# Gated recurrent mixing layer followed by a top-two mixture of experts

A Trainium2 kernel in Tile, and a series of changes to it. Each change is traced through the code, then its result is given.

The kernel mixes 1024 tokens in two halves of 512, routes every token to two of 32 experts, and combines the expert outputs with a final normalisation. Expert weights stream through a ring of `RA` = 17 raw buffers that `load` fills, on SP for nearly all of them; `piece` splits half a raw buffer into a `hi` tile (ACT) and a `lo` tile (DVE), and `mm3` multiplies with both on PE. A dynamic loop `tc.For_i(0, nov, 1)` handles overflow slots first, and then an unrolled loop runs `gate_up`, `glu`, `htrans` and `down` for each expert. Pool gathers token rows by `src` and scatters results by `dst`. Tracked tile accesses give the semaphores, a tile's slot is freed once all its accessors have run, and `manual_schedule` holds the named engines to the written order.

## The inputs

The reference program's inputs, by name, type and shape:

~~~text
x: float32 [1, 1024, 1024]
g_mix: float32 [1, 1024]
w_in: float32 [1, 1024, 4616]
b_if: float32 [1, 8]
conv_q: float32 [1, 4, 512]
conv_k: float32 [1, 4, 512]
g_head: float32 [1, 512]
w_pool: float32 [1, 4, 128, 128]
pool_scale: float32 [1, 512]
w_br_a: float32 [1, 512, 1024]
w_br_b: float32 [1, 512, 1024]
w_out: float32 [1, 1024, 1024]
g_ffn: float32 [1, 1024]
w_rg: float32 [1, 1024, 4]
b_rg: float32 [1, 4]
w_re: float32 [1, 1024, 32]
b_re: float32 [1, 32]
w_e_gate: float32 [1, 32, 1024, 512]
w_e_up: float32 [1, 32, 1024, 512]
w_e_down: float32 [1, 32, 512, 1024]
g_final: float32 [1024]
~~~

## The kernel

This version passes the check below. Parts that the changes do not touch are left out, as marked.

~~~python
from collections import deque
from contextlib import ExitStack
import concourse.bass as bass
import concourse.tile as tile
from concourse import mybir
from concourse.bass import ds
from concourse.masks import make_identity
from concourse._compat import with_exitstack
F32 = mybir.dt.float32
F32R = mybir.dt.float32r
BF = mybir.dt.bfloat16
I32 = mybir.dt.int32
U32 = mybir.dt.uint32
AF = mybir.ActivationFunctionType
OP = mybir.AluOpType
AX = mybir.AxisListType
P = 128
S = 1024
D = 1024
KT = D // P
TT = S // P
HS = 512
TH = HS // P
DP = 512
H = 4
DH = 128
NE = 32
NG = 4
EG = 8
FE = 512
EPS = 1e-6
BIG = 65536.0
NEG = -1.0e30
C_U, C_Q, C_K, C_V, C_O, C_I, C_F, C_GA, C_GB = 0, 512, 1024, 1536, 2048, 2560, 2564, 2568, 3592
# ... lines 35 to 39 left out
):
    nc = tc.nc
    dbg = dbg or (lambda name, ap: None)
    PSUM = bass.MemoryType.PSUM
# ... lines 44 to 48 left out
    cp = ctx.enter_context(tc.tile_pool(name="cp", bufs=1))
    dram = ctx.enter_context(tc.tile_pool(name="dram", bufs=1, space=bass.MemoryType.DRAM))
    xtd = dram.tile([S, D], F32, name="xtd")
    x1d = dram.tile([HS, D], F32, name="x1d")
    yd = dram.tile([2 * S, D], F32, name="yd")
    def bcast(row, n):
        return bass.AP(tensor=row.tensor, offset=row.offset, ap=[[0, P], [1, n]])
    identf = cp.tile([P, P], F32, name="identf")
    iotaf = cp.tile([P, P], F32, name="iotaf")
    pcol = cp.tile([P, 1], F32, name="pcol")
    onesf = cp.tile([P, NE], F32, name="onesf")
    gates = cp.tile([P, TT, 2], F32, name="gates")
    eids = cp.tile([P, TT, 2], F32, name="eids")
    ranks = cp.tile([P, TT, 2], F32, name="ranks")
    src = cp.tile([P, NE], I32, name="src")
    dst = cp.tile([P, NE], I32, name="dst")
    nov_i = cp.tile([1, 1], I32, name="nov_i")
    dn = ctx.enter_context(ExitStack())
    cd = dn.enter_context(tc.tile_pool(name="cd", bufs=1))
    sm = dn.enter_context(tc.tile_pool(name="sm", bufs=2))
    wp = dn.enter_context(tc.tile_pool(name="wp", bufs=2))
    bxs = ctx.enter_context(ExitStack())
    rp = ctx.enter_context(tc.tile_pool(name="rp", bufs=2, side="right"))
    b8 = ctx.enter_context(tc.tile_pool(name="b8", bufs=4, side="right"))
    bx = bxs.enter_context(tc.tile_pool(name="bx", bufs=6))
    pt = bxs.enter_context(tc.tile_pool(name="pt", bufs=1))
    phs = ctx.enter_context(ExitStack())
    ph = phs.enter_context(tc.tile_pool(name="ph", bufs=1, side="right"))
    pp = dn.enter_context(tc.tile_pool(name="pp", bufs=1, space=PSUM))
    st = {"tk": 0, "every": 4}
    def blk(shape, dt, name):
        return b8.tile(shape, dt, name=name, tag="b8")
    def bl2(shape, dt, name):
        return rp.tile(shape, dt, name=name, tag="b2")
    def blx(shape, dt, name):
        return bx.tile(shape, dt, name=name, tag="bx")
    def t2(shape, dt, name):
        return pt.tile(shape, dt, name=name, tag="t2", bufs=6)
    def t4(t, shape, name, pool=rp, tag="t4"):
        if t % 2 == 0:
            st[tag + name] = pool.tile([P, 2] + shape[1:], F32, name=f"{name}{t}", tag=tag)
        return st[tag + name][:, t % 2]
    def acc(shape, name):
        return pp.tile(shape, F32, name=name, tag="acc", bufs=4)
    def mps(shape, name):
        return pp.tile(shape, F32, name=name, tag="mps", bufs=4)
    xr = [blk([P, 2, D], F32, f"xr{t}") for t in range(2)]
    xr = [xr[t // 2][:, t % 2, :] for t in range(TH)]
    gmixb = cd.tile([P, D], F32, name="gmixb", tag="gb", bufs=2)
    raw0 = [wp.tile([P, 4, 256], F32, name=f"raw0{kh}", tag="raw", bufs=3) for kh in range(2)]
    def vo_src(n, ch, kh):
        c0 = (C_V if n == 0 else C_O) + ch * 256
        return w_in[kh * HS:(kh + 1) * HS, c0:c0 + 256].rearrange("(k p) c -> p k c", p=P)
# ... lines 102 to 108 left out
    epsc = cd.tile([P, 2], F32, name="epsc")
# ... lines 110 to 112 left out
    identb = ph.tile([P, P], BF, name="identb")
    jp = t2([P, P], I32, "jp")
    nc.gpsimd.iota(jp, pattern=[[1, P]], base=0, channel_multiplier=-1)
    maskn = ph.tile([P, P], BF, name="maskn")
    ustrict = cd.tile([P, P], BF, name="ustrict")
    onesb = cd.tile([P, P], BF, name="onesb")
# ... lines 119 to 121 left out
    pcol_i = cd.tile([P, 1], I32, name="pcol_i")
    nc.gpsimd.iota(pcol_i, pattern=[[0, 1]], base=0, channel_multiplier=1)
    gheadb = ph.tile([P, DP], F32, name="gheadb")
    chn = cd.tile([P, 44], F32, name="chn")
    chv = ph.tile([44, P], F32, name="chv")
    bi = ph.tile([H, 2], F32, name="bi")
    wr = cd.tile([P, KT, NG + NE], F32, name="wr")
    brb = cd.tile([P, NG + NE], F32, name="brb")
    def consts():
        nc.gpsimd.tensor_copy(identb, identf)
        nc.gpsimd.tensor_scalar(maskn, jp, 0.0, NEG, op0=OP.is_lt, op1=OP.mult)
        nc.gpsimd.tensor_scalar(ustrict, jp, 0.0, None, op0=OP.is_gt)
        nc.gpsimd.tensor_copy(iotaf, iota_i)
        nc.gpsimd.tensor_copy(pcol, pcol_i)
        nc.gpsimd.memset(onesf, 1.0)
        for g in range(4):
            nc.gpsimd.tensor_scalar(rcnt[:, g, :], iotaf[:, 0:16], 1.0, float(2 ** (g + 1)), op0=OP.add, op1=OP.min)
    def late_consts():
        for n, sr in ((0, conv_q), (1, conv_k)):
            nc.sync.dma_start(chv[16 * n:16 * n + 16], sr[0].rearrange("j (c p) -> (j c) p", p=P))
        nc.sync.dma_start(chv[32:36], pool_scale[0].rearrange("(c p) -> c p", p=P))
        nc.sync.dma_start(chv[36:44], g_ffn[0].rearrange("(c p) -> c p", p=P))
        nc.sync.dma_start(gheadb, bcast(g_head[0], DP))
        tpc = mps([P, 44], "tpc")
        nc.tensor.transpose(tpc, chv, identf[0:44, 0:44])
        nc.vector.tensor_scalar(chn[:, 0:32], tpc[:, 0:32], 0.5, None, op0=OP.mult)
        nc.vector.tensor_copy(chn[:, 32:44], tpc[:, 32:44])
    for n in range(2):
        nc.sync.dma_start(bi[:, n:n + 1], b_if[0, n * H:(n + 1) * H].rearrange("(h o) -> h o", o=1))
    rcnt = ph.tile([P, 4, 16], F32, name="rcnt")
    def late_consts2():
        wpl_r = t2([P, 4, P], F32, "wplr")
        nc.sync.dma_start(wpl_r, w_pool[0].rearrange("g c d -> c g d"))
        split(wpl_h, wpl_l, wpl_r)
        nc.vector.tensor_scalar(gheadb, gheadb, 0.5, None, op0=OP.mult)
        nc.vector.reciprocal(rcnt, rcnt)
    rst = ph.tile([H, P], F32, name="rst")
    nc.vector.memset(rst, 1.0)
    zhist = ph.tile([P, 8, 3], F32, name="zhist")
    nc.gpsimd.memset(zhist, 0.0)
    uhist = ph.tile([P, 4, 16], F32, name="uhist")
    nc.gpsimd.memset(uhist, 0.0)
    mprev = ph.tile([H, 1], F32, name="mprev")
    nc.gpsimd.memset(mprev, 0.0)
    ohr = cd.tile([P, TT, 2, P], BF, name="ohr")
    enc = cd.tile([P, TT, 2, 3, NE], BF, name="enc")
    nc.gpsimd.memset(enc, 0.0)
    tp1 = cd.tile([P, TT], F32, name="tp1")
    for t in range(TT):
        nc.gpsimd.memset(tp1[:, t:t + 1], float((t + 1) * P))
    prevsum = cd.tile([P, NE], BF, name="prevsum")
    nc.gpsimd.memset(prevsum, 0.0)
    def m2(shape, name):
        return ph.tile(shape, F32, name=name, tag="m2", bufs=5)
    def rsqrt(out_ap, v, shape, pool_name, fast=False, explog=False):
        y = sm.tile(shape, F32, name=pool_name + "y", tag="ny" + str(shape[1]))
        a = sm.tile(shape, F32, name=pool_name + "a", tag="na" + str(shape[1]))
        ti = sm.tile(shape, I32, name=pool_name + "i", tag="ni" + str(shape[1]))
# ... lines 180 to 193 left out
    def split(hi, lo, src):
        nc.scalar.activation(hi, src, AF.Copy)
        nc.vector.tensor_tensor(lo, src, hi.bitcast(F32), op=OP.subtract)
    def wpiece(src, shape, name, raw=None):
        if raw is None:
            raw = wp.tile([P] + shape, F32, name=name + "r", tag="raw", bufs=3)
            nc.sync.dma_start(raw, src)
        hi = wp.tile([P] + shape, F32R, name=name + "h", tag="whi", bufs=2)
        lo = wp.tile([P] + shape, F32R, name=name + "l", tag="wlo", bufs=2)
        split(hi, lo, raw)
        return hi, lo
    def wcol(w, c0, nk, name):
        return wpiece(w.rearrange("(k p) c -> p k c", p=P)[:, :, c0:c0 + P], [nk, P], name)
    wpl_h = ph.tile([P, 4, P], F32R, name="wpl_h")
    wpl_l = ph.tile([P, 4, P], F32R, name="wpl_l")
    def mm3(o, ah, al, bh, bl, first, last):
        nc.tensor.matmul(o, ah, bh, start=first, stop=False)
        nc.tensor.matmul(o, ah, bl, start=False, stop=False)
        nc.tensor.matmul(o, al, bh, start=False, stop=last)
    queue = deque()
    def bg(*items):
        queue.extend(items)
    def tick():
        st["tk"] += 1
        if queue and st["tk"] >= st["every"]:
            st["tk"] = 0
            c = queue.popleft()
            c[0](*c[1:])
    def flush():
        while queue:
            c = queue.popleft()
            c[0](*c[1:])
    man = ctx.enter_context(ExitStack())
    man.enter_context(tc.manual_schedule(engines={mybir.EngineType.PE}))
    def p0(hf, t):
        g = hf * TH + t
        if t == 0:
            if hf:
                st["gmix"] = cd.tile([P, D], F32, name="gmixb1", tag="gb", bufs=2)
# ... lines 233 to 239 left out
        else:
            xt = wp.tile([P, D], F32, name=f"x{g}", tag="raw", bufs=3)
            nc.sync.dma_start(xt, xf[g * P:(g + 1) * P])
        xn = t4(t, [P, D], f"xn{hf}")
        ss = sm.tile([P, 1], F32, name=f"ss{g}", tag="ss")
        nc.scalar.activation(xn, xt, AF.Square, accum_out=ss)
        rs = sm.tile([P, 1], F32, name=f"rs{g}", tag="rs")
# ... lines 247 to 249 left out
        else:
            r0_ = sm.tile([P, 1], F32, name=f"r0{g}", tag="ny1")
            a0 = sm.tile([P, 1], F32, name=f"a0{g}", tag="na1")
# ... lines 253 to 257 left out
            eng.scalar_tensor_tensor(rs, a0, 1.5, r0_, op0=OP.add, op1=OP.mult)
        if hf == 0 and t % 2:
            xm = blk([P, D], F32, f"xm{g}")
            nc.gpsimd.tensor_tensor(xm, xt, st["gmix"], op=OP.mult)
# ... lines 262 to 264 left out
        for i in range(2):
# ... lines 266 to 269 left out
            split(st["hh", hf][i][:, :, t * P:(t + 1) * P], st["hl", hf][i][:, :, t * P:(t + 1) * P], tp)
    def zT(hf, o, piece, mid=()):
        wh, wl = piece
        hh, hl = st["hh", hf], st["hl", hf]
        for k in range(KT):
            mm3(o, wh[:, k, :], wl[:, k, :], hh[k // 4][:, k % 4, :], hl[k // 4][:, k % 4, :], k == 0, k == KT - 1)
            tick()
            for km, c in mid:
                if km == k:
                    c[0](*c[1:])
    def u_if(hf):
        raw = ph.tile([P, KT, 8], F32, name=f"ifr{hf}", tag="ifr", bufs=1)
        nc.sync.dma_start(raw, w_in.rearrange("(k p) c -> p k c", p=P)[:, :, C_I:C_I + 8])
        ifh = wp.tile([P, KT, P], F32R, name=f"ifh{hf}", tag="whi", bufs=2)
        ifl = wp.tile([P, KT, P], F32R, name=f"ifl{hf}", tag="wlo", bufs=2)
# ... lines 285 to 305 left out
        rows = ph.tile([P, HS], F32, name=f"rows{hf}", tag="rows")
        if hf == 0:
            nc.gpsimd.memset(rows, 0.0)
        r_s = ph.tile([H, HS], F32, name=f"r_s{hf}", tag="r_s")
# ... lines 310 to 320 left out
    def u_cols(hf):
# ... lines 322 to 325 left out
        acol = ph.tile([P, TH, H], F32, name=f"acol{hf}", tag="acol")
        nc.vector.tensor_copy(acol, ctp[:, :, 0:H])
        ecol = ph.tile([P, TH, 68], F32, name=f"ecol{hf}", tag="ecol")
        nc.scalar.activation(ecol, ctp[:, :, 32:100], AF.Exp)
        wst = ph.tile([P, TH, H], F32, name=f"wst{hf}", tag="wst")
        nc.vector.tensor_scalar(wst, ecol[:, :, 64:68], DH ** -0.5, None, op0=OP.mult)
        wint = ph.tile([P, TH, H], F32, name=f"wint{hf}", tag="wint")
        nc.vector.tensor_copy(wint, ecol[:, :, 0:H])
        st["acol"], st["ecol"], st["wst"], st["wint"] = acol, ecol, wst, wint
    def u_dec(hf):
        decp = mps([P, TH * H], f"decp{hf}")
        nc.tensor.matmul(decp, identf[:, P - 1:P].to_broadcast([P, P]), st["wint"].rearrange("p c h -> p (c h)"),
                         start=True, stop=True)
        dec = ph.tile([P, TH, H], F32, name=f"dec{hf}", tag="dec")
        nc.vector.tensor_copy(dec.rearrange("p c h -> p (c h)"), decp)
        st["dec"] = dec
    def u_qk(hf, n, h):
        if n == 0 and h == 0:
            st["qk"] = [bl2([P, H, HS], F32, f"q{hf}"), bl2([P, H, HS], F32, f"k{hf}")]
        o = acc([P, HS], f"z{hf}{n}{h}")
# ... lines 346 to 352 left out
        def wj(j):
            c = 16 * n + 4 * j + h
            return chn[:, c:c + 1]
# ... lines 356 to 361 left out
    def u_vo(hf, n, ch, lead=False):
# ... lines 363 to 370 left out
        o = [acc([P, 2, 256], f"vo{hf}{n}{ch}{i}") for i in range(2)]
        def part(kh, t, piece):
            wh, wl = piece
            ts = slice(t * P, (t + 1) * P)
            for k in range(4):
                mm3(o[t // 2][:, t % 2, :], hh[kh][:, k, ts], hl[kh][:, k, ts], wh[:, k, :], wl[:, k, :],
                    kh == 0 and k == 0 and t % 2 == 0, kh == 1 and k == 3 and t % 2 == 1)
                if k % 2:
                    tick()
# ... lines 380 to 393 left out
        else:
            for kh in range(2):
                piece = wpiece(vo_src(n, ch, kh), [4, 256], f"wv{hf}{n}{ch}{kh}")
                for t in range(TH):
                    part(kh, t, piece)
        for i in range(2):
            if n == 0:
# ... lines 401 to 409 left out
    def ml_w(hf, c):
        g = hf * TH + c
        cs = slice(c * P, (c + 1) * P)
        wps = mps([P, H, P], f"wps{g}")
        nc.tensor.matmul(wps, identb, maskn[:, None, :].to_broadcast([P, H, P]), start=True, stop=False)
        for h in range(H):
            nc.tensor.matmul(wps[:, h, :], identf[0:H, h:h + 1].to_broadcast([H, P]), st["r"][:, cs],
# ... lines 417 to 421 left out
    def ml_s(hf, c):
        g = hf * TH + c
        cs = slice(c * P, (c + 1) * P)
        qT, kT = st["qk"]
        sps = mps([P, H, P], f"sps{g}")
        for h in range(H):
            nc.tensor.matmul(sps[:, h, :], kT[:, h, cs], qT[:, h, cs], start=True, stop=True)
        pm = m2([P, H, P], f"pm{g}")
        nc.vector.scalar_tensor_tensor(pm, sps, DH ** -0.5, st["wgt", c], op0=OP.mult, op1=OP.mult)
        st["pm", c] = pm
    def ml_k(hf, c):
        g = hf * TH + c
        cs = slice(c * P, (c + 1) * P)
        qT, kT = st["qk"]
        ktp = mps([P, H, P], f"ktp{g}")
        for h in range(H):
            nc.tensor.transpose(ktp[:, h, :], kT[:, h, cs], identf)
        kw = m2([P, H, P], f"kw{g}")
        nc.vector.tensor_tensor(kw, ktp, st["wst"][:, c, :][:, :, None].to_broadcast([P, H, P]), op=OP.mult)
        st["kw", c] = kw
    def ml_n(hf, c, h2):
# ... lines 443 to 450 left out
        if g:
            C_prev = st["C", g - 1]
            ep = mps([P, 2, 256], f"ep{g}{h2}")
            for i in range(2):
                h = 2 * h2 + i
                nc.tensor.matmul(ep[:, i, 0:129], qT[:, h, cs], C_prev[:, h, 0:129], start=True, stop=True)
            nc.vector.tensor_tensor(nm[:, hs2, 0:129], ep[:, :, 0:129],
                                    wint[:, c, hs2][:, :, None].to_broadcast([P, 2, 129]), op=OP.mult)
        itp = mps([P, 2, 256], f"itp{g}{h2}")
        for i in range(2):
            h = 2 * h2 + i
            nc.tensor.matmul(itp[:, i, 0:129], pm[:, h, :], v1[:, c, h, 0:129], start=True, stop=True)
        if g:
            nc.vector.tensor_tensor(nm[:, hs2, 0:129], nm[:, hs2, 0:129], itp[:, :, 0:129], op=OP.add)
        else:
            nc.vector.tensor_copy(nm[:, hs2, 0:129], itp[:, :, 0:129])
    def ml_u(hf, c, h2):
# ... lines 468 to 470 left out
        if h2 == 0:
            st["C", g] = ph.tile([P, H, 130], F32, name=f"C{g}", tag="C", bufs=2)
        C_new = st["C", g]
        cps = mps([P, 2, 256], f"cps{g}{h2}")
        for i in range(2):
            h = 2 * h2 + i
            nc.tensor.matmul(cps[:, i, 0:129], kw[:, h, :], v1[:, c, h, 0:129], start=True, stop=True)
        for i in range(2):
            h = 2 * h2 + i
# ... lines 480 to 484 left out
    def ml_h(hf, c):
        g = hf * TH + c
        nm = st["nm", c]
        sb = ph.tile([P, H, 6], F32, name=f"st{g}", tag="st", bufs=2)
        mv = ph.tile([P, H, 2], F32, name=f"mv{g}", tag="mv", bufs=2)
# ... lines 490 to 494 left out
        den = ph.tile([P, H, 1], F32, name=f"den{g}", tag="den", bufs=2)
# ... lines 496 to 498 left out
        vr = ph.tile([P, H], F32, name=f"vr{g}", tag="vr", bufs=2)
# ... lines 500 to 502 left out
        sc = ph.tile([P, H], F32, name=f"sc{g}", tag="sc", bufs=2)
# ... lines 504 to 511 left out
    def ml_c(hf, c):
        g = hf * TH + c
        cs = slice(c * P, (c + 1) * P)
        if c == 0:
            st["hmh"] = blx([P, H, HS], F32R, f"hmh{hf}")
            st["hml"] = blx([P, H, HS], F32R, f"hml{hf}")
        hps = mps([P, H, P], f"hps{g}")
        for h in range(H):
            nc.tensor.transpose(hps[:, h, :], st["hm", c][:, h, :], identf)
        split(st["hmh"][:, :, cs], st["hml"][:, :, cs], hps)
# ... lines 522 to 547 left out
    def u_po(hf, g):
        dh, dl = st["d", g]
        po = acc([P, HS], f"po{hf}{g}")
        mm3(po, wpl_h[:, g, :], wpl_l[:, g, :], dh, dl, True, True)
        psc = chn[:, 32 + g:33 + g]
        plh, pll = st["plh"], st["pll"]
        nc.scalar.activation(plh[:, g, :], po, AF.Copy, scale=psc)
        nc.vector.scalar_tensor_tensor(pll[:, g, :], po, psc, plh[:, g, :].bitcast(F32), op0=OP.mult, op1=OP.subtract)
    def branch(o, piece, j, sh, sl):
        wh, wl = piece
        for k in range(4):
            mm3(o, wh[:, k, j * P:(j + 1) * P], wl[:, k, j * P:(j + 1) * P], sh[:, k, :], sl[:, k, :], k == 0, k == 3)
            tick()
    def brpiece(w, c, name):
        return wpiece(w[:, c * 256:(c + 1) * 256].rearrange("(k p) c -> p k c", p=P), [4, 256], name)
# ... lines 563 to 594 left out
    def perm(ap):
        return ap.rearrange("p (c q k) -> p c k q", c=2, k=4)
    def p4_start(hf):
        st["gffn"] = cd.tile([P, D], F32, name=f"gffnb{hf}", tag="gb", bufs=2)
# ... lines 599 to 605 left out
        if hf:
            st["gffnp"] = cd.tile([P, D], F32, name="gffnp", tag="gb", bufs=2)
            nc.gpsimd.tensor_copy(st["gffnp"].rearrange("p (c k q) -> p c k q", c=2, k=4), perm(st["gffn"]))
            x1p = [r1.tile([P, 2, D], F32, name=f"x1{hf}{i}") for i in range(2)]
# ... lines 610 to 616 left out
        st["ssq"] = sm.tile([P, TH, 2], F32, name=f"ssq{hf}", tag="ssq", bufs=1)
    def finish(hf, t, ch, o):
        g = hf * TH + t
        x1 = st["x1", hf][t]
        xs = x1[:, ch * 512:(ch + 1) * 512]
        nc.vector.scalar_tensor_tensor(xs, o, 0.5, xs, op0=OP.mult, op1=OP.add)
        sq = sm.tile([P, 512], BF, name=f"fsq{g}{ch}", tag="fsq", bufs=1)
        nc.scalar.activation(sq, xs, AF.Square, accum_out=st["ssq"][:, t, ch:ch + 1])
        if ch == 1 and hf == 0:
            nc.sync.dma_start(x1d[g * P:(g + 1) * P], x1)
    def rt_tr(hf, t, k2):
        g = hf * TH + t
        if k2 == 0:
            if not hf:
                st["xT", t] = t4(t, [P, KT, P], f"xqT{hf}")
            elif t == 1:
                st["xT", t] = wp.tile([P, KT, P], F32, name=f"xqT{g}", tag="raw", bufs=3)
            else:
                st["xT", t] = cd.tile([P, KT, P], F32, name=f"xqT{g}", tag="gb", bufs=2)
# ... lines 636 to 639 left out
    def rt_lg(gr, t):
        hf, t0, n = gr
        if t == t0:
            st["lp", t0] = pp.tile([P, n, NG + NE], F32, name=f"lp{hf}{t0}", tag="acc", bufs=4)
        for k in range(KT):
            nc.tensor.matmul(st["lp", t0][:, t - t0, :], st["xT", t][:, k, :], wr[:, k, :], start=k == 0, stop=k == KT - 1)
    def wo_src(ch, kk):
        return w_out[kk * 256:(kk + 1) * 256, ch * 512:(ch + 1) * 512].rearrange("(k p) c -> p k c", p=P)
    def wo_piece(hf, ch, kk, n=0):
        return wpiece(wo_src(ch, kk), [2, 512], f"wo{hf}{ch}{kk}{n}")
    def wo_mm(hf, ch, kk, piece, t, first, last):
        if first:
            st["oo", t] = acc([P, 512], f"wo{hf}{ch}{t}")
        wh, wl = piece
        ts = slice(t * P, (t + 1) * P)
        for k in range(2):
            k8 = 2 * kk + k
            mm3(st["oo", t], st["mgh", k8 // 4][:, k8 % 4, ts], st["mgl", k8 // 4][:, k8 % 4, ts],
                wh[:, k, :], wl[:, k, :], first and k == 0, last and k == 1)
            if hf:
                tick()
        if last:
            finish(hf, t, ch, st["oo", t])
    def b3(ap, shape):
        return ap.to_broadcast(shape)
    def drain(*gens):
        gens = list(gens)
        while gens:
            for g in list(gens):
                if next(g, g) is g:
                    gens.remove(g)
    def rt_rs(gr):
        hf, t0, n = gr
        ssq = st["ssq"]
        rv = sm.tile([P, n], F32, name=f"frv{hf}{t0}", tag=f"frv{hf * t0}", bufs=1)
        nc.vector.tensor_tensor(rv, ssq[:, t0:t0 + n, 0], ssq[:, t0:t0 + n, 1], op=OP.add)
        nc.vector.tensor_scalar(rv, rv, 1.0 / D, EPS, op0=OP.mult, op1=OP.add)
        rs = sm.tile([P, n], F32, name=f"frs{hf}{t0}", tag=f"frs{hf * t0}", bufs=1)
        rsqrt(rs, rv, [P, n], f"fn{hf}{t0}", explog=False)
        for t in range(n):
            st["rs", t0 + t] = rs[:, t:t + 1]
# ... lines 681 to 696 left out
    def half_tile(gr, shape, dt, name):
        hf, t0, n = gr
        if t0 == 0:
            st[name] = sm.tile([P, TH] + shape, dt, name=f"{name}{hf}", tag=name, bufs=1)
        return st[name][:, t0:t0 + n]
# ... lines 702 to 752 left out
    def rt_rank_mm(gr):
        hf, t0, n = gr
        both = st["rt", t0][5]
        rp = mps([P, n, NE], f"rp{hf}{t0}")
        for t in range(n):
            nc.tensor.matmul(rp[:, t, :], onesb, prevsum, start=True, stop=False)
            for t_ in range(t):
                nc.tensor.matmul(rp[:, t, :], onesb, both[:, t_, :], start=False, stop=False)
            nc.tensor.matmul(rp[:, t, :], ustrict, both[:, t, :], start=False, stop=True)
        st["rp", t0] = rp
    def rt_enc(gr, act=False):
# ... lines 764 to 774 left out
    def rt_prev(gr):
        hf, t0, n = gr
        for t in range(n):
            nc.vector.tensor_tensor(prevsum, prevsum, st["rt", t0][5][:, t, :], op=OP.add)
            yield
# ... lines 780 to 790 left out
    def rt_xq(gr, t, pool=()):
        hf = gr[0]
        g = hf * TH + t
        xq = wp.tile([P, 2, 4, P], F32, name=f"xq{g}", tag="raw", bufs=3) if hf else t4(t, [P, 2, 4, P], f"xq{hf}")
# ... lines 795 to 808 left out
    def rt_gate(hf):
# ... lines 810 to 812 left out
        ng = sm.tile([P, n, 4], F32, name=f"ng{hf}", tag="ng", bufs=1)
        ge = sm.tile([P, n, NG], F32, name=f"ge{hf}", tag="ge", bufs=1)
# ... lines 815 to 828 left out
    RING = (("t4", 2, 0), ("b2", 1, 0), ("r0", 3, 1), ("b2", 1, 0), ("r1", 6, 1), ("b8", 4, 2))
    ring = [(tag, pool) for tag, n, pool in RING for _ in range(n)]
    RA = len(ring)
    raws = {}
    order = []
    for e in range(NE + 1):
        if e < NE:
            order += [(e, c) for c in range(4)]
        if e:
            order += [(e - 1, 4), (e - 1, 5)]
    where = {ec: n for n, ec in enumerate(order)}
    def rawslot(n, shape, name):
        tag, pool = ring[n % RA]
        pool = rp if pool == 0 else b8 if pool == 2 else r0 if tag == "r0" else r1
        return pool.tile(shape, F32, name=name, tag=tag, bufs=2 if pool is rp else dict((a, b) for a, b, _ in RING)[tag])
    def load(n, q=nc.sync):
        e, c = order[n]
        if c < 4:
            w = w_gate if c < 2 else w_up
            srcap = w[e, (c % 2) * 512:(c % 2) * 512 + 512, :].rearrange("(p k) f -> p k f", k=4)
            raws[n] = raws.get(n) or rawslot(n, [P, 4, FE], f"rw{n}")
        else:
            srcap = w_down[e, (c - 4) * 256:(c - 4) * 256 + 256, :].rearrange("(p k) f -> p k f", k=2)
            raws[n] = raws.get(n) or rawslot(n, [P, 4, FE], f"rw{n}")
        dst_ = raws[n] if c < 4 else raws[n].rearrange("p a b -> p (a b)").rearrange("p (a b) -> p a b", a=2)
        q.dma_start(dst_, srcap)
    def run(*calls):
        for c in calls:
            c[0](*c[1:])
    for hf in range(2):
# ... lines 859 to 863 left out
        if hf == 0:
            u_vo(0, 0, 0, True)
            consts()
            run(vo[1])
# ... lines 868 to 874 left out
            def rank0():
                rt_rank_mm(gr)
                rt_enc(gr)
                drain(rt_rank(gr))
                drain(rt_prev(gr))
# ... lines 880 to 903 left out
        for c in range(KT):
            u_gb(hf, c)
            if hf:
                if c == 0:
                    phs.close()
                    r0 = ctx.enter_context(tc.tile_pool(name="r0", bufs=1, side="right", reuse_waits="tile"))
                    load(0)
                    load(1)
                elif c <= 3:
                    load(c + 2)
                elif c == 5:
                    load(2)
        if hf:
            bxs.close()
            r1 = ctx.enter_context(tc.tile_pool(name="r1", bufs=1, side="right", reuse_waits="tile"))
        p4_start(hf)
        for ch in range(2):
            pcs = []
            for kk in range(4):
                pcs.append(wo_piece(hf, ch, kk))
                for t in range(TH - hf * ch):
                    wo_mm(hf, ch, kk, pcs[kk], t, kk == 0, kk == 3)
                if hf == 0 and kk % 2 == 0:
                    p0(1, 2 * ch + kk // 2)
                if hf and 4 * ch + kk < 7:
                    load(6 + 4 * ch + kk, nc.scalar)
    ga_, gc_, gb_ = (1, 0, 2), (1, 2, 1), (1, 3, 1)
    t = TH - 1
    wo_mm(1, 1, 2, pcs[2], t, True, False)
    wo_mm(1, 1, 3, pcs[3], t, False, False)
    rt_rs((1, 0, 3))
    pcs[0] = wo_piece(1, 1, 0, 1)
    pcs[1] = wo_piece(1, 1, 1, 1)
    load(13)
    load(14)
    st["f1"] = sm.tile([P, 6], F32, name="f1", tag="f1", bufs=1)
    st["ssq0"] = st["f1"][:, 0:1]
    nc.vector.tensor_scalar(st["ssq0"], st["ssq"][:, t, 0:1], D * EPS, None, op0=OP.add)
    vman = ExitStack()
    vman.enter_context(tc.manual_schedule(engines={mybir.EngineType.DVE, mybir.EngineType.SP}))
    run((rt_tr, 1, 0, 0), (rt_tr, 1, 0, 1), (rt_tr, 1, 1, 0), (rt_tr, 1, 1, 1), (rt_lg, ga_, 0))
    st["every"], st["tk"] = 1, 0
    bg((run, (rt_lg, ga_, 1), (rt_tr, 1, 2, 0)), (rt_tr, 1, 2, 1))
    wo_mm(1, 1, 0, pcs[0], t, False, False)
    rt_xq(ga_, 0, (0, 1))
    load(15)
    rt_xq(ga_, 1, (0, 1))
    load(16)
    rt_xq(gc_, 2, (0, 1))
    drain(rt_top(ga_))
    wo_mm(1, 1, 1, pcs[1], t, False, True)
    rt_lg(gc_, 2)
    rt_rank_mm(ga_)
    run((rt_tr, 1, t, 0), (rt_tr, 1, t, 1), (rt_lg, gb_, t))
    rt_enc(ga_)
    def rs_xq():
        yield from rt_rs1(t)
        yield
        rt_xq(gb_, t, (1,))
    drain(rs_xq(), rt_top(gc_), rt_prev(ga_))
    rt_rank_mm(gc_)
    rt_enc(gc_, True)
    def after():
        yield from rt_prev(gc_)
        yield from rt_rank(ga_)
        yield from rt_rank(gc_)
# ... lines 970 to 973 left out
    def decode(idp, n, src, dst, pool, name):
        f = pool.tile([P, n], F32, name=name + "f", tag="idf", bufs=1)
        nc.vector.tensor_scalar(f, idp[:, 0, :], 0.0, BIG, op0=OP.is_equal, op1=OP.mult)
        nc.vector.scalar_tensor_tensor(src, idp[:, 0, :], -float(P), f, op0=OP.add, op1=OP.add)
        nc.vector.scalar_tensor_tensor(dst, idp[:, 1, :], float(S), src, op0=OP.mult, op1=OP.add)
    rt_rank_mm(gb_)
    rt_enc(gb_, True)
    drain(rt_rank(gb_))
    cnp = mps([P, NE], "cnp")
    idp = mps([P, 2, NE], "idp")
    for n in range(2 * TT):
# ... lines 985 to 987 left out
        nc.tensor.matmul(idp[:, 0, :], ohr[:, n // 2, n % 2, :], e_[:, 2, :], start=False, stop=n == 2 * TT - 1)
    nc.tensor.matmul(cnp, onesb, prevsum, start=True, stop=False)
    nc.tensor.matmul(cnp, onesb, both[:, 0, :], start=False, stop=True)
    decode(idp, NE, src, dst, sm, "id")
    nbi = cp.tile([P, NE], I32, name="nbi")
    nbf = cp.tile([P, NE], F32, name="nbf")
    cum = cp.tile([P, NE], F32, name="cum")
# ... lines 995 to 1001 left out
    dn.close()
    mo = ctx.enter_context(ExitStack())
    mp = mo.enter_context(tc.tile_pool(name="mp", bufs=1, reuse_waits="tile"))
    mq = mo.enter_context(tc.tile_pool(name="mq", bufs=1, space=PSUM, reuse_waits="tile"))
    PAD = (41792 - 41088) // 4
    early = {}
    def mt(shape, dt, name, tag, bufs):
        if early.get(tag):
            return early[tag].pop(0)
        return mp.tile(shape, dt, name=name, tag=tag, bufs=bufs)
    ov = {}
    for tag, shape, dt, bufs in (("ys", [D], F32, 2), ("xl", [2, FE], F32, 1), ("xh", [KT, P], F32, 1), ("hp", [2, 2, P], F32, 1),
                                 ("hh", [4, P], F32, 1), ("hl", [4, P], F32R, 1), ("pad", [PAD], F32, 1), ("whi2", [1024], F32R, 1),
                                 ("whi1", [1024], F32R, 1), ("whi0", [1024], F32R, 1), ("xg", [D], F32, 2), ("wlo", [1024], F32R, 2)):
        ts = [mp.tile([P] + shape, dt, name=f"{tag}_{n}", tag=tag, bufs=bufs) for n in range(bufs)]
        if tag == "xg":
            xgs = ts
        elif tag in ("wlo", "whi0", "whi1", "whi2", "hl", "ys"):
            early[tag] = ts
        else:
            ov[tag] = ts[0]
    ov["ys"] = list(early["ys"])
    nc.gpsimd.memset(xgs[0], 0.0)
    def gather(e):
        nc.gpsimd.indirect_dma_start(out=xgs[e % 2], out_offset=None, in_=xtd,
                                     in_offset=bass.IndirectOffsetOnAxis(ap=src[:, e:e + 1], axis=0),
                                     bounds_check=S - 1, oob_is_err=False)
    def xtrans(e):
        xg = xgs[e % 2]
        xh = mt([P, KT, P], F32R, f"xh{e}", "xh", 1)
        xl = mt([P, KT, P], F32R, f"xl{e}", "xl", 1)
        for k2 in range(2):
            tp = mq.tile([P, 4, P], F32, name=f"tp{e}{k2}", tag="tr", bufs=2)
            for k in range(4):
                nc.tensor.transpose(tp[:, k, :], xg[:, (4 * k2 + k) * P:(4 * k2 + k + 1) * P], identf)
            split(xh[:, 4 * k2:4 * k2 + 4, :], xl[:, 4 * k2:4 * k2 + 4, :], tp)
        st["x", e] = (xh, xl)
    def piece(ec, half, ld=True):
        if (ec, half) in pre:
            return pre.pop((ec, half))
        n = where[ec]
        if ld and half == 0 and n + RA < 6 * NE:
            load(n + RA)
        rw = raws[n]
        hi = mt([P, 1024], F32R, f"wh{n}{half}", f"whi{(2 * n + half) % 3}", 1)
        lo = mt([P, 1024], F32R, f"wl{n}{half}", "wlo", 2)
        sl = rw.rearrange("p k f -> p (k f)")[:, half * 1024:(half + 1) * 1024]
        split(hi, lo, sl)
        return hi, lo
    def gate_up(e, n, mid=None):
        xh, xl = st["x", e]
        o = mq.tile([P, FE], F32, name=f"gu{e}{n}", tag="gu", bufs=4)
        for c in range(2):
            for half in range(2):
                wh, wl = piece((e, 2 * n + c), half)
                for k in range(2):
                    kk = 4 * c + 2 * half + k
                    fs = slice(k * FE, (k + 1) * FE)
                    mm3(o, xh[:, kk, :], xl[:, kk, :], wh[:, fs], wl[:, fs], kk == 0, kk == KT - 1)
                if mid and c == 0 and half == 1:
                    mid[0](*mid[1:])
        return o
    def glu(e, og, ou):
        hp = mt([P, 2, 2, P], F32, f"hp{e}", "hp", 1)
        nc.scalar.activation(hp, og.rearrange("p (c q k) -> p c k q", c=2, k=2), AF.Silu)
        nc.vector.tensor_tensor(hp, hp, ou.rearrange("p (c q k) -> p c k q", c=2, k=2), op=OP.mult)
        st["hp", e] = hp
    def htrans(e):
        hp = st["hp", e]
        tp = mq.tile([P, 4, P], F32, name=f"th{e}", tag="tr", bufs=2)
        for k in range(4):
            nc.tensor.transpose(tp[:, k, :], hp[:, k // 2, k % 2, :], identf)
        hh = mt([P, 4, P], F32R, f"hh{e}", "hh", 1)
        hl = mt([P, 4, P], F32R, f"hl{e}", "hl", 1)
        split(hh, hl, tp)
        st["h", e] = (hh, hl)
    scat = []
    def down(e):
        hh, hl = st["h", e]
        yo = [mq.tile([P, 512], F32, name=f"y{e}{n}", tag="yo", bufs=2) for n in range(2)]
        for c in range(2):
            for k in range(2):
                kk = 2 * c + k
                wh, wl = piece((e, 4 + c), k)
                for n in range(2):
                    ns = slice(n * 512, (n + 1) * 512)
                    mm3(yo[n], hh[:, kk, :], hl[:, kk, :], wh[:, ns], wl[:, ns], kk == 0, kk == 3)
        ys = mt([P, D], F32, f"ys{e}", "ys", 2)
        for n in range(2):
            nc.scalar.activation(ys[:, n * 512:(n + 1) * 512], yo[n], AF.Copy)
        return ys
    def scatter(e, ys):
        sc = nc.gpsimd.indirect_dma_start(out=yd, out_offset=bass.IndirectOffsetOnAxis(ap=dst[:, e:e + 1], axis=0),
                                          in_=ys, in_offset=None, bounds_check=2 * S - 1, oob_is_err=False)
        for o_ in scat:
            tc.declare_no_dep(sc.ins, o_.ins, reason="rows of other slots")
        scat.append(sc)
        return sc
    spm = ctx.enter_context(ExitStack())
    spm.enter_context(tc.manual_schedule(engines={mybir.EngineType.SP, mybir.EngineType.Pool}))
    gather(0)
    pre = {}
    nov = nc.values_load(nov_i[0:1, 0:1], min_val=0, max_val=16)
    spm.close()
    for n_ in range(2):
        pre[((0, 0), n_)] = piece((0, 0), n_, False)
    man.close()
    with tc.For_i(0, nov, 1) as it:
        le = mp.tile([P, NE], F32, name="ole", tag="ole")
        nc.vector.tensor_scalar(le, cum, iotaf[:, ds(it, 1)], None, op0=OP.is_le)
        ebs = mp.tile([P, 2], F32, name="ebs", tag="ebs")
        nc.vector.reduce_sum(ebs[:, 0:1], le, axis=AX.X)
        oe_i = mp.tile([1, 1], I32, name="oe_i", tag="oe_i")
        nc.vector.tensor_scalar(oe_i, ebs[0:1, 0:1], float(NE - 1), None, op0=OP.min)
        nc.vector.tensor_tensor(le, le, cum, op=OP.mult)
        nc.vector.reduce_max(ebs[:, 1:2], le, axis=AX.X)
        nc.vector.tensor_tensor(ebs[:, 1:2], iotaf[:, ds(it, 1)], ebs[:, 1:2], op=OP.subtract)
        nc.vector.tensor_scalar(ebs[:, 1:2], ebs[:, 1:2], 1.0, float(P), op0=OP.add, op1=OP.mult)
        em = mp.tile([P, TT, 2], F32, name="em", tag="em")
        nc.vector.tensor_scalar(em, eids, ebs[:, 0:1], None, op0=OP.is_equal)
        rk = mp.tile([P, TT, 2], F32, name="rk", tag="rk")
        nc.vector.tensor_scalar(rk, ranks, ebs[:, 1:2], None, op0=OP.subtract)
        oidp = mq.tile([P, 2, 1], F32, name="oidp", tag="tr", bufs=2)
        for n in range(2 * TT):
            oh = mp.tile([P, P], BF, name="oh", tag="oh", bufs=2)
            nc.vector.tensor_scalar(oh, iotaf, rk[:, n // 2, n % 2:n % 2 + 1], None, op0=OP.is_equal)
            en = mp.tile([P, 3], BF, name="en", tag="en", bufs=2)
            emn = em[:, n // 2, n % 2:n % 2 + 1]
# ... lines 1130 to 1134 left out
        osrc = mp.tile([P, 1], I32, name="osrc", tag="osrc")
        odst = mp.tile([P, 1], I32, name="odst", tag="odst")
# ... lines 1137 to 1143 left out
        for k2 in range(2):
            tp = mq.tile([P, 4, P], F32, name="otp", tag="tr", bufs=2)
# ... lines 1146 to 1152 left out
        for n, w in ((0, w_gate), (1, w_up)):
            o = mq.tile([P, FE], F32, name=f"ogu{n}", tag="gu", bufs=4)
            for c in range(2):
                for half in range(2):
                    wt = wts[nw % len(wts)]
                    nw += 1
                    nc.sync.dma_start(wt, w[ds(er, 1), c * 512:(c + 1) * 512, :].rearrange(
                        "o (p k) f -> p (o k) f", k=4)[:, 2 * half:2 * half + 2, :])
                    for k in range(2):
                        kk = 4 * c + 2 * half + k
                        nc.tensor.matmul(o, xT[:, kk, :], wt[:, k, :], start=kk == 0, stop=kk == KT - 1)
            ps.append(o)
# ... lines 1165 to 1167 left out
        tp = mq.tile([P, 4, P], F32, name="otp", tag="tr", bufs=2)
        for k in range(4):
            nc.tensor.transpose(tp[:, k, :], hp[:, k // 2, k % 2, :], identf)
        hT = ov["hh"]
        nc.vector.tensor_copy(hT, tp)
        yo = [mq.tile([P, 512], F32, name=f"oy{n}", tag="yo", bufs=2) for n in range(2)]
        for c in range(2):
            for k in range(2):
                wt = wts[nw % len(wts)]
                nw += 1
                nc.sync.dma_start(wt.rearrange("p k f -> p (k f)"), w_down[ds(er, 1), c * 256:(c + 1) * 256, :].rearrange(
                    "o (p k) f -> p (o k) f", k=2)[:, k, :])
                for n in range(2):
                    nc.tensor.matmul(yo[n], hT[:, 2 * c + k, :], wt[:, n, :], start=c == 0 and k == 0,
                                     stop=c == 1 and k == 1)
        ys = ov["ys"][0]
        for n in range(2):
            nc.vector.tensor_copy(ys[:, n * 512:(n + 1) * 512], yo[n])
        nc.gpsimd.indirect_dma_start(out=yd, out_offset=bass.IndirectOffsetOnAxis(ap=odst[:, 0:1], axis=0),
                                     in_=ys, in_offset=None, bounds_check=2 * S - 1, oob_is_err=False)
    man = ctx.enter_context(ExitStack())
    man.enter_context(tc.manual_schedule(engines={mybir.EngineType.PE}))
    nc.gpsimd.memset(xgs[1], 0.0)
    gather(1)
    load(RA)
    pre[((0, 1), 0)] = piece((0, 1), 0)
    xtrans(0)
    def y_lo(t):
        return nc.sync.dma_start(zs[t], yd[2 * t * P:(2 * t + 2) * P].rearrange("(a p) d -> p a d", p=P))
    def z_lo(t):
        for a in range(2):
            nc.vector.scalar_tensor_tensor(zs[t][:, a, :], zs[t][:, a, :], gates[:, 2 * t + a, 0:1], x1s[t][:, a, :],
                                           op0=OP.mult, op1=OP.add)
    for e in range(NE + 1):
        if e < NE:
            og = gate_up(e, 0, (htrans, e - 1) if e else None)
            glu(e, og, gate_up(e, 1))
            if e + 2 < NE:
                gather(e + 2)
            if e + 1 < NE:
                xtrans(e + 1)
        else:
            htrans(e - 1)
        if e == NE:
            zs = [rawslot(6 * NE + t, [P, 2, D], f"z{t}") for t in range(TH)]
            yhi = [rawslot(6 * NE + 4 + t, [P, 2, D], f"yh{t}") for t in range(TH)]
            rawslot(6 * NE + 8, [P, 2, D], "spare")
            gfb = rawslot(6 * NE + 9, [P, D], "gfb")
# ... lines 1216 to 1228 left out
    sm = ctx.enter_context(tc.tile_pool(name="smf", bufs=1))
    warm = sm.tile([P, 1], F32, name="warm")
    nc.scalar.activation(warm, ys[:, 0:1], AF.Square)
    nc.scalar.activation(warm, warm, AF.Sqrt)
    def y_hi(t):
        nc.sync.dma_start(yhi[t], yd[S + 2 * t * P:S + (2 * t + 2) * P].rearrange("(a p) d -> p a d", p=P))
    ss = sm.tile([P, TT], F32, name="oss")
    rs = sm.tile([P, TT], F32, name="ors")
    na = sm.tile([P, TT], F32, name="ona")
    def fin_m(t, a):
        g = 2 * t + a
        xa, yj = zs[t][:, a, :], yhi[t][:, a, :]
        nc.vector.scalar_tensor_tensor(xa, yj, gates[:, g, 1:2], xa, op0=OP.mult, op1=OP.add)
        nc.scalar.activation(yj, xa, AF.Square, accum_out=ss[:, g:g + 1])
    def fin_s(t):
        gs = slice(2 * t, 2 * t + 2)
        nc.vector.tensor_scalar(ss[:, gs], ss[:, gs], 1.0 / D, EPS, op0=OP.mult, op1=OP.add)
        nc.scalar.activation(rs[:, gs], ss[:, gs], AF.Sqrt)
    def fin_r(t):
        gs = slice(2 * t, 2 * t + 2)
        r, n, v = rs[:, gs], na[:, gs], ss[:, gs]
        nc.vector.reciprocal(r, r)
        nc.vector.tensor_tensor(n, r, r, op=OP.mult)
        nc.vector.scalar_tensor_tensor(n, n, -0.5, v, op0=OP.mult, op1=OP.mult)
        nc.vector.scalar_tensor_tensor(r, n, 1.5, r, op0=OP.add, op1=OP.mult)
    def fin_o(t, a, pool):
        g = 2 * t + a
        xa, yj, r = zs[t][:, a, :], yhi[t][:, a, :], rs[:, g:g + 1]
        if pool:
            nc.scalar.activation(yj, xa, AF.Copy, scale=r)
            nc.gpsimd.tensor_tensor(yj, yj, gfb, op=OP.mult)
        else:
            nc.vector.scalar_tensor_tensor(yj, xa, r, gfb, op0=OP.mult, op1=OP.mult)
    def fin_d(t, a):
        g = 2 * t + a
        nc.sync.dma_start(of[g * P:(g + 1) * P], yhi[t][:, a, :])
    fs = ctx.enter_context(ExitStack())
    fs.enter_context(tc.manual_schedule(engines={mybir.EngineType.DVE, mybir.EngineType.Activation}))
    for t in range(TH):
        y_hi(t)
    for t in range(TH):
        z_lo(t)
    run((fin_m, 0, 0), (fin_m, 0, 1), (fin_m, 1, 0), (fin_s, 0), (fin_m, 1, 1), (fin_r, 0), (fin_o, 0, 1, True), (fin_o, 0, 0, False),
        (fin_s, 1), (fin_m, 2, 0), (fin_r, 1), (fin_o, 1, 1, True), (fin_o, 1, 0, False), (fin_m, 2, 1),
        (fin_s, 2), (fin_m, 3, 0), (fin_r, 2), (fin_o, 2, 1, True), (fin_m, 3, 1), (fin_o, 2, 0, False), (fin_s, 3), (fin_r, 3),
        (fin_o, 3, 0, False), (fin_o, 3, 1, False))
    for t in range(TH):
        for a in range(2):
            fin_d(t, a)
_INS = ['x', 'g_mix', 'w_in', 'b_if', 'conv_q', 'conv_k', 'g_head', 'w_pool', 'pool_scale', 'w_br_a', 'w_br_b',
        'w_out', 'g_ffn', 'w_rg', 'b_rg', 'w_re', 'b_re', 'w_e_gate', 'w_e_up', 'w_e_down', 'g_final']
_OUTS = [((1, 1024, 1024), 'float32')]
def kernel(**inputs):
    import numpy as _np
    import concourse.bacc as _bacc
    import concourse.tile as _tile
    from concourse import mybir as _mybir
    from concourse.bass_utils import run_bass_kernel_spmd as _run
    nc = _bacc.Bacc("TRN2", target_bir_lowering=False, num_devices=1)
    arrays, args = {}, []
    for name in _INS:
        a = _np.ascontiguousarray(inputs[name])
        arrays[f"in_{name}_dram"] = a
        args.append(nc.dram_tensor(f"in_{name}_dram", a.shape, _mybir.dt.from_np(a.dtype), kind="ExternalInput").ap())
    for i, (shape, dtype) in enumerate(_OUTS):
        dt = _mybir.dt.from_np(_np.dtype(dtype))
        args.append(nc.dram_tensor(f"out_{i}_dram", shape, dt, kind="ExternalOutput").ap())
# ... lines 1296 to 1300 left out
~~~

## The check

Each version is built for the chip and then run in the instruction-level simulator with its race detector on. The run must end, and the outputs must be finite and agree with the reference within bounds. A version can fail by a data race (a PSUM bank conflict among them), a semaphore race, a deadlock, NaN or inf, wrong values, a read of memory that it has not written, or a refusal by the build. The simulator fills memory that was never written with NaN and refuses most reads of bytes that still belong to an earlier tile. Tile gives a tile its slot at its first write; tiles of one tag take their slots in the order in which the code first writes them, while other ready work may be reordered; a deadlock over slots is found when the kernel is built.

## Change 1, to the kernel above

~~~diff
--- before.py
+++ after.py
@@ -1101,10 +1101,10 @@
     spm.enter_context(tc.manual_schedule(engines={mybir.EngineType.SP, mybir.EngineType.Pool}))
     gather(0)
     pre = {}
+    for n_ in range(3):
+        pre[((0, n_ // 2), n_ % 2)] = piece((0, n_ // 2), n_ % 2)
     nov = nc.values_load(nov_i[0:1, 0:1], min_val=0, max_val=16)
     spm.close()
-    for n_ in range(2):
-        pre[((0, 0), n_)] = piece((0, 0), n_, False)
     man.close()
     with tc.For_i(0, nov, 1) as it:
         le = mp.tile([P, NE], F32, name="ole", tag="ole")
~~~

The change makes the first three weight pieces of expert 0, with their ring loads, ahead of `values_load` inside the SP and Pool manual schedule, replacing two made after it. Two things are to be checked: whether the second `load(RA)` after the loop leaves `raws[RA]` holding the right data, and whether all three `lo` tiles can get one of the two `wlo` slots before `For_i`.

`piece((0, 0), 0)` now runs with `ld` true and calls `load(RA)`, with `RA` = 17. The later `load(RA)` finds the tile through `raws.get(n)` and copies the same `w_gate` rows into it again. Its reader is in expert 3, after both writes, so `raws[RA]` holds the right data.

`early["wlo"]` holds two tiles, and the pieces of `(0, 0)` take both. The third `lo` is a new tile of a tag with `bufs=2`. The two slots are freed only by the `mm3` calls of `gate_up(0, 0)`, written after `For_i`, while the third `lo` write is written before it. The write waits for matmuls past the loop.

The third piece holds a fault on SP, which comes first in the written order because `piece` calls `load` before `split`. `load(18)` needs a `t4` slot. `raws[17]` took that of `raws[0]`, and `raws[1]` keeps the other until `piece((0, 1), 1)` reads it, past the loop. In SP's written order `values_load`, the source of `nov`, stands behind `load(18)`.

Verdict: it deadlocks.

Result: the version deadlocked.

~~~text
DeadlockException: Deadlock detected!
Tile rw20_6593 (needed by I-6594, InstDMACopy from kernel.py::854) is waiting for a slot of tag 'r0' of pool 'r0' (bufs=3); all of that tag's slots are held by rw3_5273, rw4_5332, rw5_5385.
Tile rw19_6571 (needed by I-6572, InstDMACopy from kernel.py::854) is waiting for a slot of tag 'b2' of pool 'rp' (bufs=2); all of that tag's slots are held by rw2_5497, rw6_5657.
Tile rw24_6713 (needed by I-6714, InstDMACopy from kernel.py::854) is waiting for a slot of tag 'r1' of pool 'r1' (bufs=6); all of that tag's slots are held by rw10_5794, rw11_5820, rw12_5846, rw7_5689, rw8_5721, rw9_5765.
Tile rw30_6885 (needed by I-6886, InstDMACopy from kernel.py::854) is waiting for a slot of tag 'b8' of pool 'b8' (bufs=4); all of that tag's slots are held by rw13_5924, rw14_5926, rw15_5998, rw16_6004.
[cut]
~~~

## Change 2, to the kernel above

~~~diff
--- before.py
+++ after.py
@@ -1036,11 +1036,11 @@
                 nc.tensor.transpose(tp[:, k, :], xg[:, (4 * k2 + k) * P:(4 * k2 + k + 1) * P], identf)
             split(xh[:, 4 * k2:4 * k2 + 4, :], xl[:, 4 * k2:4 * k2 + 4, :], tp)
         st["x", e] = (xh, xl)
-    def piece(ec, half, ld=True):
+    def piece(ec, half):
         if (ec, half) in pre:
             return pre.pop((ec, half))
         n = where[ec]
-        if ld and half == 0 and n + RA < 6 * NE:
+        if half == 0 and n + RA < 6 * NE:
             load(n + RA)
         rw = raws[n]
         hi = mt([P, 1024], F32R, f"wh{n}{half}", f"whi{(2 * n + half) % 3}", 1)
@@ -1098,13 +1098,11 @@
         scat.append(sc)
         return sc
     spm = ctx.enter_context(ExitStack())
-    spm.enter_context(tc.manual_schedule(engines={mybir.EngineType.SP, mybir.EngineType.Pool}))
+    spm.enter_context(tc.manual_schedule(engines={mybir.EngineType.SP}))
     gather(0)
     pre = {}
     nov = nc.values_load(nov_i[0:1, 0:1], min_val=0, max_val=16)
     spm.close()
-    for n_ in range(2):
-        pre[((0, 0), n_)] = piece((0, 0), n_, False)
     man.close()
     with tc.For_i(0, nov, 1) as it:
         le = mp.tile([P, NE], F32, name="ole", tag="ole")
~~~

The change drops the `ld` argument of `piece`, the two pieces made before the overflow loop, and Pool from the manual schedule around `gather(0)`. Two things are to be checked: whether `gather(0)` stays ordered after the writes of `src` and `xgs[0]`, and whether the `wlo` slots suffice when the piece of `(0, 1)` is made before both pieces of `(0, 0)`.

`decode` writes `src` on DVE, `nc.gpsimd.memset(xgs[0], 0.0)` writes the buffer on Pool, and `gather(0)` reads `src[:, e:e + 1]` and writes `xgs[0]`. These are a read after write and a write after write on tracked tiles, so both get semaphores from the access history. `manual_schedule` only fixes an engine's issue order, and dropping Pool from it removes neither edge.

After the loop, `piece((0, 1), 0)` takes the first of the two tiles in `early["wlo"]`. In `gate_up(0, 0)`, half 0 of `(0, 0)` takes the second, and half 1 needs a freed slot. PE runs in written order, so the six matmuls on half 0 come first; they need no other piece. They free the second slot, half 1 takes it, and the piece of `(0, 1)` is read after that. The three `hi` tiles have the tags `whi2`, `whi0` and `whi1`, one slot each.

`load(RA)` is now issued twice, into one tile with the same rows. Its `t4` slot comes from `raws[0]`, whose splits need nothing from it.

Verdict: it passes the check.

Result: the version passed the check.

## Change 3, on top of change 2

~~~diff
--- before.py
+++ after.py
@@ -1187,8 +1187,8 @@
     man.enter_context(tc.manual_schedule(engines={mybir.EngineType.PE}))
     nc.gpsimd.memset(xgs[1], 0.0)
     gather(1)
-    load(RA)
-    pre[((0, 1), 0)] = piece((0, 1), 0)
+    for n_ in range(3):
+        pre[((0, n_ // 2), n_ % 2)] = piece((0, n_ // 2), n_ % 2)
     xtrans(0)
     def y_lo(t):
         return nc.sync.dma_start(zs[t], yd[2 * t * P:(2 * t + 2) * P].rearrange("(a p) d -> p a d", p=P))
~~~

The change replaces the separate `load(RA)` and single early piece after the overflow loop with three pieces made in order of use. Two things are to be checked: whether the third piece's `wlo` slot can be freed by `gate_up(0, 0)` without that matmul work waiting on the third piece, and whether `piece` itself issues each of the loads `RA` and `RA + 1` exactly once.

The first two pieces take both tiles of `early["wlo"]`, and the third `lo` waits for one of those slots. No loop stands between the pieces and `gate_up(0, 0)`. The `man` schedule entered here names only PE, and in the first kernel, which passes, a third `lo` likewise stands ahead of `xtrans(0)`, so DVE may write the `xl` of `xtrans(0)` while the third `lo` waits. PE then runs the six matmuls of `c` = 0, `half` = 0, which read `xh`, `xl` and the first piece alone. The Trainium skill's page "TensorE: Matmul & The Clock Gate" states that matmuls complete in program order, so these finish before the ones that read the third piece. The first slot is freed and the third `lo` is written.

`piece((0, 0), 0)` has `half == 0` and `n` = 0, so it calls `load(17)`; `piece((0, 0), 1)` calls none; `piece((0, 1), 0)` calls `load(18)`. When `gate_up` asks for these three, `pre.pop` returns before the load line, so each load is issued once. `raws[18]` takes the slot of `raws[1]` after `piece((0, 1), 1)` has read it, in the same straight-line code.

Verdict: it passes the check.

Result: the version passed the check.

## Change 4, to the kernel above

~~~diff
--- before.py
+++ after.py
@@ -1040,7 +1040,7 @@
         if (ec, half) in pre:
             return pre.pop((ec, half))
         n = where[ec]
-        if ld and half == 0 and n + RA < 6 * NE:
+        if half == 0 and n + RA < 6 * NE:
             load(n + RA)
         rw = raws[n]
         hi = mt([P, 1024], F32R, f"wh{n}{half}", f"whi{(2 * n + half) % 3}", 1)
@@ -1189,8 +1189,6 @@
     man.enter_context(tc.manual_schedule(engines={mybir.EngineType.PE}))
     nc.gpsimd.memset(xgs[1], 0.0)
     gather(1)
-    load(RA)
-    pre[((0, 1), 0)] = piece((0, 1), 0)
     xtrans(0)
     def y_lo(t):
         return nc.sync.dma_start(zs[t], yd[2 * t * P:(2 * t + 2) * P].rearrange("(a p) d -> p a d", p=P))
~~~

The change lets the pre-loop call of `piece` issue the load of `RA`, and removes the explicit `load(RA)` and the early piece of `(0, 1)` after the loop. Two things are to be checked: whether `raws[RA]` takes its slot only after both splits of `raws[0]` have read it, and whether `gate_up(0, 0)` still finds or makes every piece with its load issued.

Tag `t4` has two slots, held by `raws[0]` and `raws[1]`. `piece((0, 0), 0, False)` now calls `load(17)`, because `ld` is no longer tested. The first write of `raws[17]` waits until every reader of `raws[0]` has run: the `activation` and the `tensor_tensor` of each half, four instructions. All four stand before `For_i`. They need `whi0`, `whi1` and the two tiles of `early["wlo"]`, which are all free, and nothing from `raws[17]`. The slot changes hands after both splits, and the loop waits for nothing behind it.

In `gate_up(0, 0)`, both halves of `(0, 0)` come out of `pre`. `raws[1]` was filled by `load(1)`, and `piece((0, 1), 0)` splits its half 0 there and calls `load(18)`. Its `lo` waits for the first `wlo` slot, which the six matmuls on half 0 of `(0, 0)`, written before it, free. `piece((0, 1), 1)` follows, with `whi0` and the second `wlo` slot freed by earlier matmuls. Its read releases `raws[1]` to `raws[18]`. No load is missing and none is issued twice.

Verdict: it passes the check.

Result: the version passed the check.

## Change 5, to the kernel above

~~~diff
--- before.py
+++ after.py
@@ -1103,8 +1103,6 @@
     pre = {}
     nov = nc.values_load(nov_i[0:1, 0:1], min_val=0, max_val=16)
     spm.close()
-    for n_ in range(2):
-        pre[((0, 0), n_)] = piece((0, 0), n_, False)
     man.close()
     with tc.For_i(0, nov, 1) as it:
         le = mp.tile([P, NE], F32, name="ole", tag="ole")
~~~

The change removes the two pieces of expert 0 made before the overflow loop, so `gate_up` makes them after it. Two things are to be checked: whether loading `RA` both explicitly and from `piece((0, 0), 0)` leaves `raws[0]` and `raws[RA]` intact for their readers, and whether the `wlo` slots can be granted with the piece of `(0, 1)` made first.

After the loop, `load(RA)` is called once directly and once from `piece((0, 0), 0)`, where `ld` is true and `n` = 0. The first write of `raws[17]` needs a `t4` slot, and `raws[0]` gives its slot up only after both of its splits have read it. Those splits run on ACT and DVE and need nothing from `raws[17]`. The second call reuses the tile through `raws.get(n)`. The Trainium skill's page "DMA: Bandwidth & Descriptors" states that one queue does not order two DMAs, but these are a tracked write after write of the same rows. The reader is `(3, 1)`, after both.

`piece((0, 1), 0)` takes one of the two `wlo` tiles and `piece((0, 0), 0)` the other. `piece((0, 0), 1)` waits for a slot. PE follows the written order, so the six matmuls on half 0 of `(0, 0)` run first and need neither of the other two pieces. They free a slot, half 1 is written and read, and `(0, 1)` comes next. No step of this chain waits for a later one.

Verdict: it passes the check.

Result: the version passed the check.

## Change 6, on top of change 3

~~~diff
--- before.py
+++ after.py
@@ -1098,9 +1098,11 @@
         scat.append(sc)
         return sc
     spm = ctx.enter_context(ExitStack())
-    spm.enter_context(tc.manual_schedule(engines={mybir.EngineType.SP}))
+    spm.enter_context(tc.manual_schedule(engines={mybir.EngineType.SP, mybir.EngineType.Pool}))
     gather(0)
     pre = {}
+    for n_ in range(3):
+        pre[((0, n_ // 2), n_ % 2)] = piece((0, n_ // 2), n_ % 2)
     nov = nc.values_load(nov_i[0:1, 0:1], min_val=0, max_val=16)
     spm.close()
     man.close()
@@ -1187,8 +1189,6 @@
     man.enter_context(tc.manual_schedule(engines={mybir.EngineType.PE}))
     nc.gpsimd.memset(xgs[1], 0.0)
     gather(1)
-    for n_ in range(3):
-        pre[((0, n_ // 2), n_ % 2)] = piece((0, n_ // 2), n_ % 2)
     xtrans(0)
     def y_lo(t):
         return nc.sync.dma_start(zs[t], yd[2 * t * P:(2 * t + 2) * P].rearrange("(a p) d -> p a d", p=P))
~~~

The change moves the three early pieces of expert 0 from after the overflow loop to before `values_load`, and adds Pool to the manual schedule there. Two things are to be checked: whether the ring loads issued in SP order can get their slots before `values_load` follows, and whether three `lo` tiles can be written to `wlo` before any matmul of `gate_up` has run.

Inside `spm`, SP follows the written order: `load(17)` from the first piece, `load(18)` from the third, then `values_load`. Both loads need one of the two `t4` slots, held by `raws[0]` and `raws[1]`. The first two pieces read both halves of `raws[0]`, so `raws[17]` gets that slot. `raws[18]` needs the slot of `raws[1]`, whose half 1 is read by `piece((0, 1), 1)` in `gate_up(0, 0)`, after `For_i`. SP stays at `load(18)`, `values_load` stands behind it, `For_i` needs `nov`, and the read that would free the slot lies past the loop. The circle is closed.

`early["wlo"]` serves the two pieces of `(0, 0)`, and the third `lo` is a new tile of the tag with two slots. Each slot is freed by matmuls of `gate_up(0, 0)`, also past the loop, while the third write stands before it. This is a second wait, on DVE. `piece` calls `load` ahead of `split`, so `load(18)` comes first in the written order; SP's circle keeps the loop from starting.

Verdict: it deadlocks.

Result: the version deadlocked.

~~~text
DeadlockException: Deadlock detected!
Tile rw20_6592 (needed by I-6593, InstDMACopy from kernel.py::854) is waiting for a slot of tag 'r0' of pool 'r0' (bufs=3); all of that tag's slots are held by rw3_5273, rw4_5332, rw5_5385.
Tile rw19_6570 (needed by I-6571, InstDMACopy from kernel.py::854) is waiting for a slot of tag 'b2' of pool 'rp' (bufs=2); all of that tag's slots are held by rw2_5497, rw6_5657.
Tile rw24_6712 (needed by I-6713, InstDMACopy from kernel.py::854) is waiting for a slot of tag 'r1' of pool 'r1' (bufs=6); all of that tag's slots are held by rw10_5794, rw11_5820, rw12_5846, rw7_5689, rw8_5721, rw9_5765.
Tile rw30_6884 (needed by I-6885, InstDMACopy from kernel.py::854) is waiting for a slot of tag 'b8' of pool 'b8' (bufs=4); all of that tag's slots are held by rw13_5924, rw14_5926, rw15_5998, rw16_6004.
[cut]
~~~
